# A change to a kernel

A Trainium2 kernel in Tile. Each change is traced through the code before it is run; then its result is given, and at the end why.

## The inputs

From the reference program:

~~~python
D_MODEL = 1024
BATCH = 1
SEQ = 512
DEPTH = 1
D_MIX = D_MODEL
W_CONF = D_MIX // 4
W_POOL = D_MIX // 4
W_SCONV = D_MIX // 4
W_ATTN = D_MIX - W_CONF - W_POOL - W_SCONV
CONF_WIDTH = 31
POOL_WINDOWS = (2, 4, 8, 16)
POOL_GROUP = W_POOL // len(POOL_WINDOWS)
SCONV_WIDTH = 3
ATTN_HEAD_DIM = 64
ATTN_HEADS = W_ATTN // ATTN_HEAD_DIM
ATTN_BLOCK = 128
SPLIT_SIZES = (W_CONF, W_CONF, W_POOL, W_SCONV, W_SCONV, W_SCONV, W_ATTN, W_ATTN, W_ATTN)
D_IN = sum(SPLIT_SIZES)
PEER_HEADS = 8
PEER_NKEYS = 128
PEER_EXPERTS = PEER_NKEYS * PEER_NKEYS
PEER_DKEY = 256
PEER_TOPK = 16
PEER_CHUNK = 128
DEEPNORM_ALPHA = (2 * DEPTH) ** 0.25
DEEPNORM_BETA = (8 * DEPTH) ** -0.25
LN_EPS = 1e-5
kernel_name = "hybrid_headgroup_peer_deepnorm"
_first_inputs = setup_inputs
_narrow_inputs = setup_inputs
~~~

The reference program's inputs, by name, type and shape:

~~~text
x: float32 [1, 512, 1024]
w_in: float32 [1, 1024, 2304]
conv_a_w: float32 [1, 31, 256]
conv_a_b: float32 [1, 256]
norm_a_g: float32 [1, 256]
norm_a_b: float32 [1, 256]
pool_w: float32 [1, 4, 64, 64]
pool_scale: float32 [1, 256]
conv_c_w: float32 [1, 3, 256]
w_out: float32 [1, 1024, 1024]
ln1_g: float32 [1, 1024]
ln1_b: float32 [1, 1024]
peer_wq: float32 [1, 1024, 2048]
peer_keys: float32 [1, 8, 2, 128, 128]
peer_u: float32 [1, 16384, 1024]
peer_v: float32 [1, 16384, 1024]
ln2_g: float32 [1, 1024]
ln2_b: float32 [1, 1024]
~~~

## The kernel

This version passes the check below. Parts that the changes do not touch are left out, as marked.

~~~python
from collections import deque
from contextlib import ExitStack
import numpy as np
import concourse.bass as bass
import concourse.tile as tile
from concourse import mybir
from concourse._compat import with_exitstack
F32 = mybir.dt.float32
FR = mybir.dt.float32r
F16 = mybir.dt.float16
BF = mybir.dt.bfloat16
I32 = mybir.dt.int32
U32 = mybir.dt.uint32
AF = mybir.ActivationFunctionType
OP = mybir.AluOpType
AX = mybir.AxisListType
PSUM = bass.MemoryType.PSUM
ALPHA = 2.0 ** 0.25
EPS = 1e-5
NEG = -1e30
T = 512
D = 1024
NI = 128
NB = T // 128
NH = 8
TOPK = 16
WINDOWS = (2, 4, 8, 16)
ROWLEN = [TOPK // (a + 1) for a in range(TOPK)]
START = np.concatenate([[0], np.cumsum(ROWLEN)[:-1]]).astype(np.float32)
NCAND = int(sum(ROWLEN))
ROWGROUPS = []
for _a in range(TOPK):
    if ROWGROUPS and ROWGROUPS[-1][2] == ROWLEN[_a]:
        ROWGROUPS[-1][1] += 1
    else:
        ROWGROUPS.append([_a, 1, ROWLEN[_a]])
SPT = 256
NU = SPT // 128
ND = T - SPT
GSCALE = 4096.0
SG = 32
TG = 512 // SG
NG = ND // TG
NQ = NI // SG
RB = 64
RAMP = 16
RFILL = 3
TFILL = (20, 12, 4, 2, 4)
NWARM = 11
GA = 3
NGAT = 8
EH = 16
SPW = (5, 3, 5)
SPB = (14, 30, 32)
GWIN = ((15, 31), (32, 62), (64, 94))
def constants():
    p = np.arange(128)
    ident = np.eye(128, dtype=np.float32)
    ntri = -(p[:, None] >= p[None, :]).astype(np.float32)
    mneg = (p[:, None] >= p[None, :]).astype(np.float32) * np.float32(NEG)
    nones = -np.ones((128, 128), np.float32)
    mean = np.full((128, 128), 1.0 / 256, np.float32)
    icnt = np.zeros((128, 2, 16), np.float32)
    for c in range(2):
        for h in range(2):
            icnt[64 * h:64 * h + 64, c, :] = 1.0 / np.minimum(np.arange(16) + 1, WINDOWS[2 * c + h])
    def rows(a):
        return np.broadcast_to(np.asarray(a, np.float32).reshape(1, -1), (128, np.size(a)))
    start = rows(np.repeat(START, TOPK))
    rank = rows(np.repeat(np.arange(TOPK), TOPK))
    dstart = rows(np.diff(START, prepend=0))
    iota = rows(np.repeat(np.arange(128), 4))
    parts = dict(ident=ident, ntri=ntri, mneg=mneg, nones=nones, mean=mean, icnt=icnt.reshape(128, 32),
                 dstart=dstart, start=start, rank=rank, iota=iota)
    where, o = {}, 0
    for k, a in parts.items():
        where[k] = (o, a.shape[1])
        o += a.shape[1]
    return np.ascontiguousarray(np.concatenate(list(parts.values()), axis=1)), where
CST, WHERE = constants()
NCS = WHERE["start"][0]
@with_exitstack
def hybrid_kernel(ctx, tc, cst, xT, x, w_in, conv_a, vec_a, pool_w, conv_c, w_out, ln,
                  wq, keysT, uT, u, v, out):
    nc = tc.nc
    act, dve, pe, pool, sp = nc.scalar, nc.vector, nc.tensor, nc.gpsimd, nc.sync
    ctx.enter_context(tc.manual_schedule())
    const = ctx.enter_context(tc.tile_pool(name="const", bufs=1))
    wts = ctx.enter_context(tc.tile_pool(name="wts", bufs=1))
    xtp = ctx.enter_context(tc.tile_pool(name="xtp", bufs=1))
    psw = ctx.enter_context(tc.tile_pool(name="psw", bufs=2, space=PSUM))
    dram = ctx.enter_context(tc.tile_pool(name="dram", bufs=1, space=bass.MemoryType.DRAM))
    def copy_act(o, i, scale=1.0):
        return act.activation(o, i, AF.Copy, scale=scale)
    def sub(o, a, b, eng=dve):
        eng.tensor_tensor(out=o, in0=a, in1=b, op=OP.subtract)
    def split(raw, hi, lo, eng=dve):
        copy_act(hi, raw)
        sub(lo, raw, hi.bitcast(F32), eng)
    def load_raw(src):
        raw = wts.tile([128, 8, 128], F32, name="wraw", bufs=3)
        sp.dma_start(raw, src)
        return raw
    def split_w(raw, eng=dve, where=wts, bufs=2):
        hi = where.tile([128, 8, 128], FR, name="whi", bufs=bufs)
        lo = where.tile([128, 8, 128], FR, name="wlo", bufs=bufs)
        split(raw, hi, lo, eng)
        return hi, lo
    def three_pass(ps, lhs, rhs, start, stop):
        (lh, ll), (rh, rl) = lhs, rhs
        pe.matmul(ps, lh, rh, start=start, stop=False)
        pe.matmul(ps, lh, rl, start=False, stop=False)
        pe.matmul(ps, ll, rh, start=False, stop=stop)
    def mm8(ps, w, xs, cols, ks=range(8)):
        for k in ks:
            three_pass(ps, (w[0][:, k, :], w[1][:, k, :]), (xs[0][:, k, cols], xs[1][:, k, cols]), k == 0, k == 7)
    ident = const.tile([128, 128], F32, name="ident")
    iota = const.tile([128, 128, 4], F16, name="iota")
    eps = const.tile([128, 1], F32, name="eps")
    one = const.tile([128, 1], F32, name="one")
    startc = const.tile([128, TOPK, TOPK], F16, name="startc")
    rankc = const.tile([128, TOPK, TOPK], F16, name="rankc")
    dstart = const.tile([128, TOPK], F32, name="dstart")
    i1T = const.tile([128, ND], F16, name="i1T")
    i2T = const.tile([128, ND], F16, name="i2T")
    gTh = const.tile([128, ND], F16, name="gTh")
    gTl = const.tile([128, ND], F16, name="gTl")
    x1Td = tuple(xtp.tile([128, 8, ND], FR, name=n) for n in ("x1Tdh", "x1Tdl"))
    x1s = [xtp.tile([128, D], F32, name=f"x1s{i}") for i in range(NU)]
    x1d = dram.tile([128, NB, D], F32, name="x1d")
    qctx = ctx.enter_context(ExitStack())
    qsp = qctx.enter_context(tc.tile_pool(name="qsp", bufs=2, side="right"))
    x1Ts = tuple(qsp.tile([128, 8, SPT], FR, name=n, bufs=1) for n in ("x1Tsh", "x1Tsl"))
    x1T = (x1Ts, x1Td)
    with ExitStack() as fctx:
        mx = fctx.enter_context(tc.tile_pool(name="mx", bufs=1))
        mixps = fctx.enter_context(ExitStack())
        fps = mixps.enter_context(tc.tile_pool(name="mps", bufs=1, space=PSUM))
        xh = mx.tile([128, 8, T], FR, name="bigh")
        xl = mx.tile([128, 8, T], FR, name="bigl")
        order = [2, 0, 12, 14, 16, 17, 3, 1, 13, 15, 4, 5, 10, 6, 11, 7, 8, 9]
        raws, splits = {}, {}
        def fetch(i):
            if i < len(order):
                raws[i] = load_raw(w_in[order[i]])
        def ready(i, eng=pool):
            if i in raws:
                splits[i] = split_w(raws.pop(i), eng)
        def ready_halves(i, eng):
            raw = raws.pop(i)
            splits[i] = [wts.tile([128, 8, 128], FR, name=n, bufs=2) for n in ("whi", "wlo")]
            for k in (slice(0, 4), slice(4, 8)):
                split(raw[:, k], *(t[:, k] for t in splits[i]), eng)
        xr = mx.tile([128, 8, T], F32, name="wo")
        def load_x(k):
            sp.dma_start(xr[:, k, :], xT[:, k, :])
        def split_x(k):
            split(xr[:, k, :], xh[:, k, :], xl[:, k, :])
        zero = mx.tile([128, T], BF, name="sp", bufs=1)
        dve.memset(zero, 0.0)
        wps = psw.tile([128, T], F32, name="w")
# ... lines 162 to 174 left out
        cva = mx.tile([128, 2, 31], F32, name="cva")
        sp.dma_start(cva, conv_a)
        va = mx.tile([128, 4, 2], F32, name="va")
        sp.dma_start(va, vec_a)
        cs = mx.tile([128, NCS], F32, name="cs")
        sp.dma_start(cs, cst[:, :NCS])
        cs2 = mx.tile([128, CST.shape[1] - NCS], F32, name="ab", bufs=1)
        sp.dma_start(cs2, cst[:, NCS:])
        cvc = mx.tile([128, 2, 3], F32, name="cvc")
        sp.dma_start(cvc, conv_c)
        pw = mx.tile([128, 2, 128], F32, name="pw")
        pool.memset(pw, 0.0)
        for g in range(4):
            h = 64 * (g % 2)
            sp.dma_start(pw[h:h + 64, g // 2, h:h + 64], pool_w[g])
        def cut(name):
            o, n = WHERE[name]
            return cs[:, o:o + n] if o < NCS else cs2[:, o - NCS:o - NCS + n]
        dve.memset(eps, EPS)
        dve.memset(one, 1.0)
        dve.tensor_copy(ident, cut("ident"))
        identb = mx.tile([128, 128], BF, name="identb")
        dve.tensor_copy(identb, cut("ident"))
        mneg = mx.tile([128, 128], BF, name="mneg")
# ... lines 199 to 202 left out
        dve.tensor_copy(dstart, cut("dstart"))
        ntri, nones, meanm = cut("ntri"), cut("nones"), cut("mean")
        tri = [mx.tile([128, 128], FR, name=n) for n in ("trir", "onesr")]
        for t, a in zip(tri, (ntri, nones)):
            dve.tensor_copy(t, a)
        icnt = cut("icnt").rearrange("p (c t) -> p c t", c=2)
        fills = deque()
        def soon(n, h):
            fills.insert(n, lambda: attn_p(h))
        def fill(n):
            for _ in range(n):
                if fills:
                    fills.popleft()()
        step = [0]
        begun = {}
        def begin(i):
            last = i == len(order) - 1
            ps = psw.tile([128, T], F32, name="w") if last else fps.tile([128, T], F32, name="b", bufs=3)
            mm8(ps, splits.pop(i), (xh, xl), slice(0, T))
            begun[i] = ps
        def project(n, consume):
            i = step[0]
            step[0] += 1
            if i not in begun:
                begin(i)
            ps = begun.pop(i)
            fetch(i + 3)
            fill(n)
            r = consume(ps)
            ready(i + 2)
            return r
        qT = mx.tile([128, 2, T], F32, name="qT")
        kvh = mx.tile([128, 4 * 2 * T + 64], F32, name="kvh")
# ... lines 236 to 238 left out
        def put(n, dst, c, scale=1.0):
            project(n, lambda ps: copy_act(dst[:, c, :], ps, scale=scale))
        def put_v(n, c):
            vT = mx.tile([128, T], F32, name="sg", bufs=2)
            project(n, lambda ps: copy_act(vT, ps))
            return vT
        def turn_v(c, vT):
            ps = psw.tile([128, NB, 128], F32, name="w")
            for b in range(NB):
                pe.transpose(ps[:, b, :], vT[:, 128 * b:128 * b + 128], ident)
            copy_act(vt[:, :, 128 * c:128 * c + 128], ps)
        OFF = [0, 512, 1024, 896]
        NK = [512, 384, 256, 128]
        att = {}
        def attn_z(h):
            c, hp = divmod(h, 2)
            rows = slice(64 * hp, 64 * hp + 64)
            z = fps.tile([128, 3 * 512], F32, name="z", bufs=1)
# ... lines 257 to 262 left out
            ab = mx.tile([128, 1280], F32, name="ab", bufs=1)
# ... lines 264 to 267 left out
        def attn_p(h):
            z, ab = att[h]
            s = mx.tile([128, 1280], F32, name="sp", bufs=1)
            dve.scalar_tensor_tensor(s, z[:, :1280], 0.0, ab, op0=OP.max, op1=OP.add)
            hi = mx.tile([128, 1280 - 128], FR, name="sh", bufs=1)
            lo = mx.tile([128, 1280 - 128], FR, name="ab", bufs=1)
            parts = [(s[:, :OFF[3]], slice(0, OFF[3])), (s[:, OFF[2]:1280], slice(OFF[3], 1280 - 128))]
            for raw, c in parts:
                copy_act(hi[:, c], raw)
            for raw, c in parts:
                sub(lo[:, c], raw, hi[:, c].bitcast(F32))
            att[h] = (z, s, hi, lo)
        def attn_s(h):
# ... lines 281 to 291 left out
            w = mx.tile([128, 1280], F32, name="ab", bufs=1)
            act.activation(w, z[:, :1280], AF.Exp)
            att[h] = w
        def attn_o(h):
# ... lines 296 to 298 left out
            if hp == 0:
                att["av"] = psw.tile([128, T], F32, name="w")
# ... lines 301 to 308 left out
        ua = mx.tile([128, 2, 30 + T], F32, name="ua")
        dve.memset(ua[:, :, :30], 0.0)
        hA = mx.tile([128, 2, T], F32, name="hA")
        def gate(n, c):
            sg = mx.tile([128, T], F32, name="sg", bufs=2)
            project(n, lambda ps: act.activation(sg, ps, AF.Sigmoid))
            return sg
        def times(dst, b):
            return lambda ps: dve.tensor_tensor(out=dst, in0=ps, in1=b, op=OP.mult)
        def value(n, c, sg):
            project(n, times(ua[:, c, 30:], sg))
            def tap(j):
                a = (hA, hB)[j % 2][:, c, :]
                src, w = ua[:, c, j:j + T], cva[:, c, j:j + 1]
                if j == 0:
                    dve.tensor_scalar(a, src, w, va[:, 0, c:c + 1], op0=OP.mult, op1=OP.add)
                elif j == 1:
                    dve.tensor_scalar(a, src, w, None, op0=OP.mult)
                else:
                    dve.scalar_tensor_tensor(a, src, w, a, op0=OP.mult, op1=OP.add)
# ... lines 329 to 331 left out
        ut = mx.tile([128, 2, 2 + T], F32, name="ut")
# ... lines 333 to 335 left out
        def short_value(n, c, g):
            project(n, times(ut[:, c, 2:], g))
            h = mx.tile([128, T], F32, name="h3", bufs=2)
            fills.append(lambda: dve.tensor_scalar(h, ut[:, c, 0:T], cvc[:, c, 0:1], None, op0=OP.mult))
            for j in range(1, 3):
                fills.append(lambda j=j: dve.scalar_tensor_tensor(h, ut[:, c, j:j + T], cvc[:, c, j:j + 1], h,
                                                                  op0=OP.mult, op1=OP.add))
            h3[c] = h
        def short_out(n, c):
            project(n, times(ut[:, c, 2:], h3[c]))
        L = 16 + T
        up, dn = slice(64, 128), slice(0, 64)
        pooled = mx.tile([128, 2, T], F32, name="pooled")
        def pool_in(n, c):
            p = mx.tile([128, L], F32, name="pp", bufs=2)
            pool.memset(p[:, :16], 0.0)
            project(n, lambda ps: copy_act(p[:, 16:], ps))
            sums = [kvh[:, 6 * T + L * i:6 * T + L * i + L] for i in range(2)]
            def dbl(dst, src, d, r):
                fills.append(lambda: dve.tensor_copy(dst[r, :d], src[r, :d]))
                fills.append(lambda: dve.tensor_tensor(out=dst[r, d:], in0=src[r, d:], in1=src[r, :L - d], op=OP.add))
            def finish(r, s, w):
                t16 = mx.tile([128, 16], F32, name="t16", bufs=2)
                fills.append(lambda: dve.scalar_tensor_tensor(pooled[r, c, 16:], s[r, 32:], 1.0 / w, p[r, 32:],
                                                              op0=OP.mult, op1=OP.subtract))
                fills.append(lambda: dve.tensor_tensor(out=t16[r], in0=s[r, 16:32], in1=icnt[r, c, :], op=OP.mult))
                fills.append(lambda: sub(pooled[r, c, :16], t16[r], p[r, 16:32]))
# ... lines 363 to 373 left out
        def pool_mix(c):
            pm = fps.tile([128, T], F32, name="b", bufs=3)
            pe.matmul(pm, pw[:, c, :], pooled[:, c, :], start=True, stop=True)
            act.activation(pooled[:, c, :], pm, AF.Copy, scale=va[:, 3, c:c + 1])
        wo = [mx.tile([128, 8, 512], F32, name=n) for n in ("wo", "wo1")]
# ... lines 379 to 418 left out
        pm = fps.tile([128, T], F32, name="b", bufs=3)
        for c in range(2):
            pe.matmul(pm, meanm, hA[:, c, :], start=c == 0, stop=c == 1)
        sq = [mx.tile([128, T], F32, name="sg", bufs=2) for c in range(2)]
# ... lines 423 to 425 left out
        ysp, wsp = {}, {}
        def y_split(k, y, hi, lo, eng=dve):
            copy_act(hi, y)
            sub(lo, y, hi.bitcast(F32), eng)
            ysp[k] = (hi, lo)
        def wo_split(k, eng=dve):
            raw = wo[0][:, k:k + 2, :]
            tiles = [wts.tile([128, 8, 128], FR, name=n, bufs=2).rearrange("p a c -> p (a c)").rearrange(
                "p (k c) -> p k c", k=2) for n in ("whi", "wlo")]
            split(raw, *tiles, eng)
            for i in range(2):
                wsp[k + i] = [t[:, i, :] for t in tiles]
        short_out(0, 0)
        attn_o(3)
        ylo = mx.tile([128, 2, T], FR, name="sh", bufs=1)
        for c in range(2):
            y_split(6 + c, qT[:, c, :], mx.tile([128, T], FR, name="pp", bufs=2), ylo[:, c, :], pool)
# ... lines 443 to 445 left out
        pv = fps.tile([128, T], F32, name="b", bufs=3)
        for c in range(2):
            pe.matmul(pv, meanm, sq[c], start=c == 0, stop=c == 1)
        rs = mx.tile([128, T], F32, name="h3", bufs=2)
        act.activation(rs, pv, AF.Sqrt, bias=eps)
        dve.reciprocal(rs, rs)
        short_out(0, 1)
        yh = mx.tile([128, 8, T], FR, name="bigh")
        ylo = mx.tile([128, 2, T], FR, name="ua")
# ... lines 455 to 461 left out
        fps = qctx.enter_context(tc.tile_pool(name="fps", bufs=1, space=PSUM))
        xb = mx.tile([128, 4, D], F32, name="bigl")
        lnr = [mx.tile([128, D], F32, name=n, bufs=1) for n in ("ab", "sp")]
# ... lines 465 to 472 left out
        first = [fps.tile([128, 512], F32, name="b", bufs=6) for _ in range(NB)]
        def mix_first(k):
            for b in range(NB):
                s = slice(128 * b, 128 * b + 128)
                three_pass(first[b], [y[:, s] for y in ysp[k]], wsp[k], k == korder[0], k == korder[-1])
        st = [mx.tile([128, 2, 6], F32, name="st", bufs=4) for _ in range(NB)]
        def add_half(b, hf, ps):
            cc = slice(512 * hf, 512 * hf + 512)
            r = xb[:, b, cc]
            dve.scalar_tensor_tensor(r, r, ALPHA, ps, op0=OP.mult, op1=OP.add)
            dve.bn_stats(st[b][:, hf, :], r)
# ... lines 484 to 490 left out
        for c in range(2):
            y_split(c, hA[:, c, :], yh[:, 4 + c, :], mx.tile([128, T], FR, name="sg", bufs=2))
# ... lines 493 to 495 left out
        wh = mx.tile([128, 8, 512], FR, name="kvh")
        wl = mx.tile([128, 8, 512], FR, name="wo")
# ... lines 498 to 504 left out
        def mix_second(b):
            s = slice(128 * b, 128 * b + 128)
            ps = fps.tile([128, 512], F32, name="b", bufs=6)
            for i, k in enumerate(korder):
                three_pass(ps, [y[:, s] for y in ysp[k]], (wh[:, k, :], wl[:, k, :]), i == 0, i == 7)
            add_half(b, 1, ps)
            mvs[b] = mx.tile([128, 2], F32, name="mv", bufs=2)
            dve.bn_aggr(mvs[b], st[b].rearrange("p a b -> p (a b)"))
        def mix_norm(b):
            r, mv = xb[:, b, :], mvs.pop(b)
            sd = mx.tile([128, 1], F32, name="sd", bufs=2)
            act.activation(sd, mv[:, 1:2], AF.Sqrt, bias=eps)
            dve.scalar_tensor_tensor(r, r, mv[:, 0:1], lnr[0], op0=OP.subtract, op1=OP.mult)
            dve.reciprocal(sd, sd)
            x1 = x1s[b] if b < NU else r
            dve.scalar_tensor_tensor(x1, r, sd, lnr[1], op0=OP.mult, op1=OP.add)
            x1t[b] = x1
        def turn_x(b):
            x1 = x1t.pop(b)
            for q in range(2):
                ps = fps.tile([128, 4, 128], F32, name="b", bufs=6)
# ... lines 526 to 535 left out
        def q_half(h, hf):
            if hf == 0:
                hq[h] = fps.tile([128, T], F32, name="b", bufs=6)
            cc = slice(256 * hf, 256 * hf + 256)
            mm8(hq[h][:, cc], hw[h], x1T[hf], slice(0, 256))
# ... lines 541 to 549 left out
    mp = ctx.enter_context(tc.tile_pool(name="mp", bufs=1))
    ring = mp.tile([128, RB, ND], F32, name="ring")
    idxs = [mp.tile([128, 128], I32, name=f"idx{i}") for i in range(NU)]
    gss = [mp.tile([128, 128], F32, name=f"gs{i}") for i in range(NU)]
    idxT = mp.tile([128, SPT], I32, name="idxT")
    usplit, uraw, gl = {}, {}, {}
    ucount = [0, 0]
    def u_load(b):
        while ucount[0] <= min(b, NI - 1):
            uraw[ucount[0]] = load_raw(uT[ucount[0]])
            ucount[0] += 1
    def u_split(b, eng=dve, *where):
        while ucount[1] <= min(b, NI - 1):
            usplit[ucount[1]] = split_w(uraw.pop(ucount[1]), eng, *where)
            ucount[1] += 1
    def h_part(b, ps, ks):
        mm8(ps, usplit[b], x1Td, slice(0, ND), ks)
        if ks[-1] == 7:
            usplit.pop(b)
            if b < RAMP:
                gl[b] = ring[:, SG + b, :]
            else:
                gl[b] = mp.tile([128, ND], F32, name="gl", bufs=2)
            act.activation(gl[b], ps, AF.Gelu_apprx_tanh)
    def h_psum():
        return psw.tile([128, 512], F32, name="w")[:, :ND]
    def h_block(b):
        h_part(b, h_psum(), range(8))
    ramp = [0, None, 0]
    extra = set()
    def ramp_split(*where):
        if ucount[1] < RAMP:
            u_load(ucount[1])
            u_split(ucount[1], pool, *where)
            u_load(ucount[1])
    def ramp_owed(n):
        while n and ramp[2]:
            ramp_split()
            ramp[2] -= 1
            n -= 1
    def ramp_fill(n, keep=False):
        for _ in range(n):
            b, k = divmod(ramp[0], 8)
            if b == ucount[1]:
                return
            if k == 0:
                ramp[1] = h_psum()
            h_part(b, ramp[1], [k])
            ramp[0] += 1
            if k == 7 and b not in extra:
                ramp[2] += 1
                if not keep:
                    ramp_owed(9)
    with ExitStack() as rctx:
        rt = rctx.enter_context(tc.tile_pool(name="rt", bufs=1, side="right"))
        keys = {}
        def keys_load(hp):
            if hp < 16:
                keys[hp] = rt.tile([128, 128], F32, name="keys", bufs=3)
                sp.dma_start(keys[hp], keysT[:, hp, :])
        for hp in range(3):
            keys_load(hp)
        bsA = rt.tile([128, NB, NH, TOPK], F32, name="bsA")
        i1A = rt.tile([128, NB, NH, TOPK], F32, name="i1A")
        i2A = rt.tile([128, NB, NH, TOPK], F32, name="i2A")
        pkz = [rt.tile([128, NB, TOPK + 1], F32, name=f"pkz{i}") for i in range(2)]
        i2z = [rt.tile([128, NB, TOPK + 1], F32, name=f"i2z{i}") for i in range(2)]
# ... lines 617 to 619 left out
        def scores(hp, q):
            ps = fps.tile([128, NB, 128], F32, name="b", bufs=6)
            for b in range(NB):
                pe.matmul(ps[:, b, :], q[:, 128 * b:128 * b + 128], keys[hp], start=True, stop=True)
            keys_load(hp + 3)
            sc = rt.tile([128, NB, 128], F32, name="sc", bufs=3)
            copy_act(sc, ps)
            return sc
        def top16(val, idx, src):
            for r8 in range(2):
                s8 = slice(8 * r8, 8 * r8 + 8)
                for b in range(NB):
                    dve.max(val[:, b, s8], src[:, b, :])
                for b in range(NB):
                    dve.max_index(idx[:, b, s8], val[:, b, s8], src[:, b, :])
                if r8 == 0:
                    for b in range(NB):
                        dve.match_replace(src[:, b, :], val[:, b, s8], src[:, b, :], -3e38)
        def route_a(hp, sc):
            h, half = divmod(hp, 2)
            if half == 0:
                tops[h] = (rt.tile([128, 2, NB, TOPK], F32, name="s_top", bufs=2),
                           rt.tile([128, 2, NB, TOPK], U32, name="i_top", bufs=2))
            s_top, i_top = tops[h]
            top16(s_top[:, half], i_top[:, half], sc)
            if half == 0:
                pool.tensor_scalar(pkz[h % 2][:, :, 1:], i_top[:, 0], 64.0, None, op0=OP.mult)
            else:
                pool.tensor_copy(i2z[h % 2][:, :, 1:], i_top[:, 1])
        def route_b(h):
            s_top, i_top = tops.pop(h)
            dl = rt.tile([128, 2, NB, TOPK], F32, name="dl", bufs=2)
            cand = rt.tile([128, NB, NCAND], F32, name="cand", bufs=2)
# ... lines 653 to 662 left out
        def lookup(val, table, delta, dt=F32):
            ge = rt.tile([128, NB, TOPK, TOPK], F16, name="ge", bufs=2)
            dve.tensor_tensor(out=ge, in0=val[:, :, None, :].to_broadcast([128, NB, TOPK, TOPK]),
                              in1=table[:, None].to_broadcast([128, NB, TOPK, TOPK]), op=OP.is_ge)
            pr = rt.tile([128, NB, TOPK, TOPK], dt, name="pr", bufs=2)
            pool.tensor_tensor(out=pr, in0=ge, in1=delta[:, :, :, None].to_broadcast([128, NB, TOPK, TOPK]), op=OP.mult)
            return pr
        def add_up(dst, pr):
            with nc.allow_low_precision(reason="whole numbers below 2**14"):
                dve.tensor_reduce(out=dst, in_=pr.rearrange("p t a s -> p t s a"), axis=AX.X, op=OP.add)
        def add_half(dst, pr):
            n = TOPK // 2
            while n:
                o = pr[:, :, :n] if n > 1 else dst[:, :, None]
                dve.tensor_tensor(out=o, in0=pr[:, :, :n], in1=pr[:, :, n:2 * n], op=OP.add)
                n //= 2
        def route_c(h, dl, cand):
            pos = rt.tile([128, NB, TOPK], U32, name="pos", bufs=2)
            top16(bsA[:, :, h, :], pos, cand)
            pf = rt.tile([128, NB, TOPK], F16, name="pf", bufs=2)
            dve.tensor_copy(pf, pos)
            return dl, pf, lookup(pf, startc, dl[:, 0])
        def route_d(h, dl, pf, pr):
            pki = rt.tile([128, NB, TOPK], I32, name="pki", bufs=2)
            add_up(pki, pr)
            sti = rt.tile([128, NB, TOPK], I32, name="sti", bufs=2)
            dve.tensor_scalar(sti, pki, 63, None, op0=OP.bitwise_and)
            i1i = rt.tile([128, NB, TOPK], I32, name="i1i", bufs=2)
            dve.tensor_scalar(i1i, pki, 6, None, op0=OP.logical_shift_right)
            bf = rt.tile([128, NB, TOPK], F16, name="bf", bufs=2)
            sub(bf, pf, sti)
            pool.tensor_copy(i1A[:, :, h, :], i1i)
            return lookup(bf, rankc, dl[:, 1], F16)
        def route_e(h, pr):
            add_half(i2A[:, :, h, :], pr)
        def wq_load(hp):
            if hp < 16:
                hraw[hp] = load_raw(wq[hp])
        def wq_split(hp):
            if hp < 16:
                hw[hp] = split_w(hraw.pop(hp), pool, rt, 3)
        def q_proj(hp):
            ps = fps.tile([128, T], F32, name="b", bufs=6)
            w = hw.pop(hp)
            for hf in range(2):
                mm8(ps[:, 256 * hf:256 * hf + 256], w, x1T[hf], slice(0, 256))
            q = rt.tile([128, T], F32, name="qs", bufs=2)
            copy_act(q, ps)
            return q
        def ramp_more(hp):
            if hp >= 14:
                extra.add(ucount[1])
                ramp_split(rt, 3)
            if hp < 16:
                ramp_fill(RFILL)
        sc, state, qs = {}, {}, {}
        for h in hps:
            q_half(h, 1)
            qs[h] = rt.tile([128, T], F32, name="qs", bufs=2)
# ... lines 722 to 726 left out
        for hp in hps:
            sc[hp] = scores(hp, qs.pop(hp))
        wq_split(3)
        ramp_split()
        route_a(0, sc.pop(0))
        for hp in range(2, 17):
            wq_split(hp + 2)
# ... lines 734 to 738 left out
            if hp > 2:
                ramp_more(hp)
            route_a(hp - 1, sc.pop(hp - 1))
            if hp < 16:
                sc[hp] = scores(hp, q)
            if hp % 2 == 0:
                h = hp // 2
                state[h - 1] = route_b(h - 1)
                if h > 1:
                    state[h - 2] = route_d(h - 2, *state[h - 2])
            else:
                h = hp // 2
                if h > 1:
                    route_e(h - 2, state.pop(h - 2))
                state[h - 1] = route_c(h - 1, *state[h - 1])
        ramp_fill(TFILL[0], True)
        gm = rt.tile([128, NB, 128], F32, name="sc", bufs=3)
# ... lines 756 to 758 left out
        sm = rt.tile([128, NB * NH], F32, name="sm")
        i1v = i1A.rearrange("p t h k -> p t (h k)")
        i2v = i2A.rearrange("p t h k -> p t (h k)")
        def turn(src):
            ps = fps.tile([128, T], F32, name="b", bufs=6)
            for b in range(SPT // 128, NB):
                pe.transpose(ps[:, 128 * b:128 * b + 128], src[:, b, :], ident)
            return ps[:, SPT:]
        state[7] = route_c(7, *state[7])
        ramp_fill(TFILL[1], True)
        ramp_owed(1)
        route_e(6, state.pop(6))
        sub(gh, bsv, bsv[:, :, 0:1].to_broadcast(every))
        act.activation(gh, gh, AF.Exp)
        state[7] = route_d(7, *state[7])
        ramp_owed(1)
        ramp_fill(TFILL[2], True)
        dve.tensor_reduce(out=sm, in_=gh, axis=AX.X, op=OP.add)
        dve.reciprocal(sm, sm)
        dve.tensor_tensor(out=gh, in0=gh, in1=sm[:, :, None].to_broadcast(every), op=OP.mult)
        ramp_owed(1)
        copy_act(i1T, turn(i1v))
        route_e(7, state.pop(7))
        gps = turn(gm)
        gf = rt.tile([128, NB, 128], F32, name="sc", bufs=3).rearrange("p t n -> p (t n)")[:, :ND]
        copy_act(gf, gps, scale=GSCALE)
        copy_act(gTh, gf)
        sub(gTl, gf, gTh)
# ... lines 787 to 790 left out
        ef = rt.tile([128, NU, 128], F32, name="ef")
        dve.scalar_tensor_tensor(ef, i1v[:, :NU, :], 128.0, i2v[:, :NU, :], op0=OP.mult, op1=OP.add)
        eps_ = fps.tile([128, T], F32, name="b", bufs=6)
# ... lines 794 to 799 left out
    def g_hot(q, tg, where, bufs):
        s = slice(tg * TG, tg * TG + TG)
        n4 = TG // 4
        def four(t):
            return t[:, s].rearrange("p (g f) -> p g f", f=4)[:, :, None, :]
        B = where.tile([128, n4, 128, 4], F16, name="ohB", bufs=bufs)
        A = where.tile([128, n4, SG, 4], F16, name="ohA", bufs=bufs)
        Ag = where.tile([128, n4, 2 * SG, 4], F16, name="ohAg", bufs=bufs)
        every = [128, n4, SG, 4]
        def hot_a():
            dve.tensor_tensor(out=A, in0=four(i1T).to_broadcast(every),
                              in1=iota[:, None, SG * q:SG * q + SG, :].to_broadcast(every), op=OP.is_equal)
        def hot_h():
            dve.tensor_tensor(out=Ag[:, :, :SG, :], in0=A, in1=four(gTh).to_broadcast(every), op=OP.mult)
        def hot_l():
            dve.tensor_tensor(out=Ag[:, :, SG:, :], in0=A, in1=four(gTl).to_broadcast(every), op=OP.mult)
        def hot_b():
            dve.tensor_tensor(out=B, in0=four(i2T).to_broadcast([128, n4, 128, 4]),
                              in1=iota[:, None].to_broadcast([128, n4, 128, 4]), op=OP.is_equal)
        return (hot_b, hot_a, hot_h, hot_l), (q, tg, B, Ag)
    def ring_parts(q):
        i = 0
        while i < SG:
            slot = (SG * q + i) % RB
            n = min(SG - i, RB - slot)
            yield i, slot, n
            i += n
    def g_token(q, tg, B, Ag, ps, t):
        g, f = divmod(t, 4)
        pe.matmul(ps[:, t, :], B[:, g, :, f], Ag[:, g, :SG, f], start=True, stop=False)
        pe.matmul(ps[:, t, :], B[:, g, :, f], Ag[:, g, SG:, f], start=False, stop=True)
    def g_out(q, tg, ps):
        for i, slot, n in ring_parts(q):
            copy_act(ring[:, slot:slot + n, tg * TG:tg * TG + TG].rearrange("p s t -> p t s"), ps[:, :, i:i + n])
    vraw, vsp, A2, af = {}, {}, {}, {}
    def v_load(b):
        if b < NI:
            vraw[b] = load_raw(v[128 * b:128 * b + 128, :].rearrange("p (a c) -> p a c", a=8))
    def v_split(b, eng=dve):
        if b < NI:
            if b < NI - 1:
                vh, vl = [mp2.tile([128, D], FR, name=n, bufs=2) for n in ("vh", "vl")]
            else:
                vh, vl = [wts.tile([128, 8, 128], FR, name=n, bufs=2).rearrange("p a c -> p (a c)") for n in ("whi", "wlo")]
            split(vraw.pop(b).rearrange("p a c -> p (a c)"), vh, vl, eng)
            vsp[b] = (vh, vl)
    def a_mul(b):
        if b < NI:
            af[b] = mp2.tile([128, ND], F32, name="af", bufs=2)
            dve.scalar_tensor_tensor(af[b], gl.pop(b), 1.0 / GSCALE, ring[:, b % RB, :], op0=OP.mult, op1=OP.mult)
    def a_high(b):
        if b < NI:
            A2[b] = mp2.tile([128, 2 * ND], FR, name="A2", bufs=2)
            copy_act(A2[b][:, :ND], af[b])
    def a_low(b):
        if b < NI:
            sub(A2[b][:, ND:], af.pop(b), A2[b][:, :ND].bitcast(F32))
    with tc.tile_pool(name="gps", bufs=4, space=PSUM) as gps, tc.tile_pool(name="gsb", bufs=1) as gsb:
        ahead = deque()
        NGH = 8 * RAMP - ramp[0] - 6
        for tg in range(NG + GA):
            if tg < NG:
                make, mm = g_hot(0, tg, gsb, GA + 1)
                for f in make:
                    f()
                ahead.append(mm)
            if tg == NG - 3:
                v_load(0)
                v_load(1)
            if tg >= GA:
                mm = ahead.popleft()
                ps = gps.tile([128, TG, SG], F32, name="g")
                for t in range(TG):
                    g_token(*mm, ps, t)
                g_out(*mm[:2], ps)
                ramp_fill((tg - GA + 1) * NGH // NG - (tg - GA) * NGH // NG)
    mp2 = ctx.enter_context(tc.tile_pool(name="mp2", bufs=1))
    dots = mp2.tile([128, 128], F32, name="dots")
    coef = mp2.tile([128, 128], F32, name="coef")
    coefT = mp2.tile([128, 4, 32], F32, name="coefT")
    expand = mp2.tile([128, 4, EH, 32], F32, name="expand")
    pacc = ctx.enter_context(tc.tile_pool(name="pacc", bufs=1, space=PSUM))
    tiles = [(t0, [pacc.tile([128, 512], F32, name=f"acc{t0}_{hf}") for hf in range(2)]) for t0 in range(SPT, T, 128)]
    facc = [pacc.tile([128, 512], F32, name=f"facc{hf}") for hf in range(2)]
    hbank, gbank = [psw.tile([128, 512], F32, name="w") for _ in range(2)]
    gats, gq, sparse = {}, deque(), deque()
    held = [0]
    def pull():
        while gq and held[0] < NGAT:
            kind, i, j = gq.popleft()
            t = mp2.tile([128, D], F32, name="gat", bufs=NGAT)
            table, idx = (u, idxs[i][:, j:j + 1]) if kind == "u" else (v, idxT[:, 128 * i + j:128 * i + j + 1])
            pool.indirect_dma_start(out=t, out_offset=None, in_=table,
                                    in_offset=bass.IndirectOffsetOnAxis(ap=idx, axis=0))
            gats[kind, i, j] = t
            held[0] += 1
    def sparse_u(i, j):
        t = gats.pop(("u", i, j))
        dve.scalar_tensor_tensor(t, t, 1.0, x1s[i], op0=OP.mult, op1=OP.mult, accum_out=dots[:, j:j + 1])
        held[0] -= 1
    def sparse_act(i):
        act.activation(coef, dots, AF.Gelu_apprx_tanh)
        dve.tensor_tensor(out=coef, in0=coef, in1=gss[i], op=OP.mult)
    def sparse_turn():
        ps = hbank[:, 256:384]
        pe.transpose(ps, coef, ident)
        copy_act(coefT.rearrange("p a b -> p (a b)"), ps)
    def sparse_expand(k):
        pool.memset(expand, 0.0)
        flat = expand.rearrange("p a b c -> p a (b c)")
        copy_act(flat[:, :, EH * k:EH * k + 33 * (EH - 1) + 1:33], coefT[:, :, EH * k:EH * k + EH])
    def sparse_v(i, r):
        ts = [gats.pop(("v", i, 32 * j + r)) for j in range(4)]
        for hf in range(2):
            for j in range(4):
                pe.matmul(facc[hf][32 * j:32 * j + 32, :], expand[:, j, r % EH, :], ts[j][:, 512 * hf:512 * hf + 512],
                          start=r == 0, stop=r == 31)
        held[0] -= 4
    fin = {}
    def finish_a(key, f, x1):
        fs = mp2.tile([128, 4], F32, name="fs", bufs=4)
        sums, mean, sd = fs[:, 0:2], fs[:, 2:3], fs[:, 3:4]
        for hf in range(2):
            cc = slice(512 * hf, 512 * hf + 512)
            dve.scalar_tensor_tensor(x1[:, cc], x1[:, cc], ALPHA, f[hf], op0=OP.mult, op1=OP.add,
                                     accum_out=sums[:, hf:hf + 1])
        dve.tensor_scalar(mean, sums[:, 0:1], sums[:, 1:2], -1.0 / D, op0=OP.add, op1=OP.mult)
        junk = mp2.tile([128, D], BF, name="junk", bufs=1)
        act.activation(junk, x1, AF.Square, bias=mean, accum_out=sd)
        fin[key] = (x1, mean, sd)
    def finish_s(key):
        sd = fin[key][-1]
        act.activation(sd, sd, AF.Sqrt, scale=1.0 / D, bias=eps)
    def finish_b(key):
        r, mean, sd = fin[key]
        dve.scalar_tensor_tensor(r, r, mean, lnp[0], op0=OP.add, op1=OP.mult)
    def finish_r(key):
        r, mean, sd = fin[key]
        dve.reciprocal(sd, sd)
    def finish_c(key, halves=(0, 1)):
        r, mean, sd = fin[key]
        for hf in halves:
            cc = slice(512 * hf, 512 * hf + 512)
            dve.scalar_tensor_tensor(r[:, cc], r[:, cc], sd, lnp[1][:, cc], op0=OP.mult, op1=OP.add)
            sp.dma_start(out[key:key + 128, cc], r[:, cc])
    def finish_d(key, halves=(0, 1)):
        r, mean, sd = fin[key]
        cc = slice(512 * halves[0], 512 * halves[-1] + 512)
        copy_act(r[:, cc], r[:, cc], scale=sd)
        for hf in halves:
            cc = slice(512 * hf, 512 * hf + 512)
            pool.tensor_tensor(out=r[:, cc], in0=r[:, cc], in1=lnp[1][:, cc], op=OP.add)
            sp.dma_start(out[key:key + 128, cc], r[:, cc])
    def add_u(i, j):
        gq.append(("u", i, j))
        sparse.append((1, lambda: sparse_u(i, j)))
    def add_v(i, r):
        for j in range(4):
            gq.append(("v", i, 32 * j + r))
        sparse.append((4, lambda: sparse_v(i, r)))
        if r == EH - 1:
            sparse.append((0, lambda: sparse_expand(1)))
    def add_act(i):
        sparse.append((0, lambda: sparse_act(i)))
    def add_turn():
        sparse.append((0, sparse_turn))
        sparse.append((0, lambda: sparse_expand(0)))
    for j in range(128):
        add_u(0, j)
# ... lines 969 to 973 left out
            add_turn()
        add_v(0, k)
    add_act(1)
    sparse.append((0, lambda: finish_a(0, facc, x1s[0])))
    for k in range(32):
        if k == 0:
            add_turn()
        add_v(1, k)
    sparse.append((0, lambda: finish_a(128, facc, x1s[1])))
    debt = [0]
    def work(n):
        debt[0] += n
        while sparse and debt[0] > 0:
            used, f = sparse.popleft()
            f()
            debt[0] -= used
            pull()
    quota = [SPW[0]] * SPB[0] + [SPW[1]] * (SPB[1] - SPB[0]) + [SPW[2]] * (SPB[2] - SPB[1])
    done, last = sum(quota), NI - 6 - len(quota)
    for i in range(last):
        quota.append((512 - done) * (i + 1) // last - (512 - done) * i // last)
    pull()
    v_split(0)
    a_mul(0)
    a_high(0)
    a_low(0)
    ramp_fill(100)
    groups = deque((q, tg) for q in range(1, NQ) for tg in range(NG))
    hot, ready_g, cur = deque(), deque(), [None, None, 0]
    def hot_next():
        if groups:
            make, mm = g_hot(*groups.popleft(), mp2, 2)
            hot.extend((mm[:2], f) for f in make)
            ready_g.append(mm)
    def hot_work(n):
        for _ in range(n):
            if hot:
                hot.popleft()[1]()
    owed = [0]
    def g_step():
        if owed[0] <= 0:
            return
        owed[0] -= 1
        if cur[0] is None:
            cur[0], cur[1], cur[2] = ready_g.popleft(), gbank.rearrange("p (t s) -> p t s", s=SG), 0
            while hot and hot[0][0] == cur[0][:2]:
                hot_work(1)
        g_token(*cur[0], cur[1], cur[2])
        cur[2] += 1
        if cur[2] == TG:
            g_out(*cur[0][:2], cur[1])
            cur[0] = None
            hot_next()
    window = {}
    for q, (lo, hi) in enumerate(GWIN, 1):
        for i in range(lo, hi):
            window[i] = ND * (i - lo + 1) // (hi - lo) - ND * (i - lo) // (hi - lo)
    def v_tile(b, i, slots):
        (vh, vl), a = vsp[b], A2[b]
        t0, acc = tiles[i]
        c = t0 - SPT
        lhs = (a[:, c:c + 128], a[:, ND + c:ND + c + 128])
        for hf in range(2):
            cc = slice(512 * hf, 512 * hf + 512)
            rhs = (vh[:, cc], vl[:, cc])
            for p, (x, y) in enumerate(((0, 0), (0, 1), (1, 0))):
                pe.matmul(acc[hf], lhs[x], rhs[y], start=b == 0 and p == 0, stop=b == NI - 1 and p == 2)
                slots()
    def h_run(b, slots):
        ps = hbank[:, :ND]
        (wh, wl) = usplit.pop(b)
        for k in range(8):
            for p, (w, x) in enumerate(((wh, 0), (wh, 1), (wl, 0))):
                pe.matmul(ps, w[:, k, :], x1Td[x][:, k, :], start=k == 0 and p == 0, stop=k == 7 and p == 2)
                slots()
        gl[b] = mp2.tile([128, ND], F32, name="gl", bufs=2)
        act.activation(gl[b], ps, AF.Gelu_apprx_tanh)
    hot_next()
    hot_next()
    for b in range(NI - 2):
        run_h = RAMP <= b + 1 < NI - 1
        n = window.get(b, 0)
        total = 36 if run_h else 12
        seen = [0, 0]
        def slots():
            seen[0] += 1
            k = n * seen[0] // total
            while seen[1] < k:
                seen[1] += 1
                owed[0] += 1
                g_step()
        if b + 2 >= RAMP:
            u_split(b + 2)
            u_load(b + 4)
        if not run_h:
            a_mul(b + 1)
        v_split(b + 1)
        v_load(b + 2)
        if n:
            hot_work(2)
        if b < len(quota):
            work(quota[b])
        if run_h:
            h_run(b + 1, slots)
            a_mul(b + 1)
        a_high(b + 1)
        if b == NI - 3:
            h_run(NI - 1, lambda: None)
        for i in range(len(tiles)):
            v_tile(b, i, slots)
            if i == 0:
                a_low(b + 1)
                if n:
                    hot_work(2)
        if b == NI - 6:
            work(1000)
    lnp = []
    for i in range(2):
        t = wts.tile([128, 8, 128], F32, name="wraw", bufs=3).rearrange("p a c -> p (a c)")
        sp.dma_start(t, ln[2 + i:3 + i, :].to_broadcast([128, D]))
        lnp.append(t)
    xres = []
    for i in range(len(tiles)):
        t = mp2.tile([128, D], F32, name="gat", bufs=NGAT)
        sp.dma_start(t, x1d[:, tiles[i][0] // 128, :])
        xres.append(t)
    a_mul(NI - 1)
    v_split(NI - 1)
    a_high(NI - 1)
    a_low(NI - 1)
    for key in (0, 128):
        finish_s(key)
        finish_b(key)
        finish_r(key)
        finish_d(key)
    t1, t2 = [t for t, acc in tiles]
    for i in range(2):
        for b in (NI - 2, NI - 1):
            v_tile(b, i, lambda: None)
        finish_a(tiles[i][0], tiles[i][1], xres[i])
        finish_s(tiles[i][0])
        finish_b(tiles[i][0])
    finish_r(t1)
    finish_c(t1, (1,))
    finish_d(t1, (0,))
    finish_r(t2)
    finish_c(t2)
def layout(inp):
# ... lines 1122 to 1132 left out
    r["w_out"] = g["w_out"][0]
    r["ln"] = np.concatenate([g[n] for n in ("ln1_g", "ln1_b", "ln2_g", "ln2_b")])
    r["wq"] = g["peer_wq"][0].reshape(8, 128, 16, 128).transpose(2, 1, 0, 3)
    r["keysT"] = g["peer_keys"][0].reshape(16, 128, 128).transpose(2, 0, 1)
    r["uT"] = g["peer_u"][0].reshape(128, 128, 8, 128).transpose(0, 3, 2, 1)
    r["u"] = g["peer_u"][0]
    r["v"] = g["peer_v"][0]
    return {k: np.ascontiguousarray(a) for k, a in r.items()}
def kernel(**inputs):
    import concourse.bacc as bacc
    from concourse.bass_utils import run_bass_kernel_spmd
    arrays = layout(inputs)
    nc = bacc.Bacc("TRN2", target_bir_lowering=False, num_devices=1)
    args = [nc.dram_tensor(f"in_{n}", a.shape, mybir.dt.from_np(a.dtype), kind="ExternalInput").ap()
            for n, a in arrays.items()]
    args.append(nc.dram_tensor("out_0", (T, D), F32, kind="ExternalOutput").ap())
    with tile.TileContext(nc) as tc:
        hybrid_kernel(tc, *args)
    r = run_bass_kernel_spmd(nc, [{f"in_{n}": a for n, a in arrays.items()}], core_ids=[0])
    return r.results[0]["out_0"].reshape(1, T, D)
~~~

## The check

Each version is built for the chip and then run in the instruction-level simulator with its race detector on. The run must end, and the outputs must be finite and agree with the reference within bounds. A version can fail by a data race, a semaphore race, a deadlock, NaN or inf, wrong values, a read of memory that it has not written, or a refusal by the build. The simulator fills memory that was never written with NaN and refuses most reads of bytes that still belong to an earlier tile. Tile gives a tile its slot at its first write; tiles of one tag take their slots in the order in which the code first writes them, while other ready work may be reordered; a deadlock over slots is found when the kernel is built. The race detector takes semaphore waits and drains, with what follows from them, as order. Queue order serves between TensorE's matmuls and transposes, except in the row-tile case below; on another engine it does not order a compute instruction's write after an earlier compute instruction's read, whatever the distance. It also counts as data races, when nothing orders them, two engines on one PSUM bank and 32-partition quadrant, reads included; two matmuls from different row tiles of one tiling mode into one bank and quadrant; and two Pool instructions in which different Q7 cores both read or both write the same 16 partitions, the cores being counted from each operand's start partition. A wait on an engine's compute instruction covers its earlier compute instructions. Most reads of SBUF or PSUM bytes last written under another tensor's name are refused, padding included.

## Change 1, to the kernel above

~~~diff
--- before.py
+++ after.py
@@ -42,17 +42,18 @@
 TG = 512 // SG
 NG = ND // TG
 NQ = NI // SG
-RB = 64
+RB = 56
 RAMP = 16
 RFILL = 3
 TFILL = (20, 12, 4, 2, 4)
 NWARM = 11
 GA = 3
-NGAT = 8
+NGAT = 9
 EH = 16
-SPW = (5, 3, 5)
-SPB = (14, 30, 32)
-GWIN = ((15, 31), (32, 62), (64, 94))
+NRAW = 3
+GWIN = ((14, 31), (38, 62), (70, 94))
+QUOTA = ((14, 5), (31, 3))
+GLAST = 6
 def constants():
     p = np.arange(128)
     ident = np.eye(128, dtype=np.float32)
@@ -98,7 +99,7 @@
         copy_act(hi, raw)
         sub(lo, raw, hi.bitcast(F32), eng)
     def load_raw(src):
-        raw = wts.tile([128, 8, 128], F32, name="wraw", bufs=3)
+        raw = wts.tile([128, 8, 128], F32, name="wraw", bufs=NRAW)
         sp.dma_start(raw, src)
         return raw
     def split_w(raw, eng=dve, where=wts, bufs=2):
@@ -834,7 +835,12 @@
     vraw, vsp, A2, af = {}, {}, {}, {}
     def v_load(b):
         if b < NI:
-            vraw[b] = load_raw(v[128 * b:128 * b + 128, :].rearrange("p (a c) -> p a c", a=8))
+            src = v[128 * b:128 * b + 128, :].rearrange("p (a c) -> p a c", a=8)
+            if b < 2:
+                vraw[b] = load_raw(src)
+            else:
+                vraw[b] = mp2.tile([128, 8, 128], F32, name="vraw", bufs=2)
+                sp.dma_start(vraw[b], src)
     def v_split(b, eng=dve):
         if b < NI:
             if b < NI - 1:
@@ -884,15 +890,23 @@
     hbank, gbank = [psw.tile([128, 512], F32, name="w") for _ in range(2)]
     gats, gq, sparse = {}, deque(), deque()
     held = [0]
+    lnp = []
+    def spare():
+        return mp2.tile([128, D], F32, name="gat", bufs=NGAT)
     def pull():
         while gq and held[0] < NGAT:
             kind, i, j = gq.popleft()
-            t = mp2.tile([128, D], F32, name="gat", bufs=NGAT)
+            t = spare()
+            gats[kind, i, j] = t
+            held[0] += 1
+            if kind == "l":
+                sp.dma_start(t, ln[2 + i:3 + i, :].to_broadcast([128, D]))
+                lnp.append(t)
+            if kind not in "uv":
+                continue
             table, idx = (u, idxs[i][:, j:j + 1]) if kind == "u" else (v, idxT[:, 128 * i + j:128 * i + j + 1])
             pool.indirect_dma_start(out=t, out_offset=None, in_=table,
                                     in_offset=bass.IndirectOffsetOnAxis(ap=idx, axis=0))
-            gats[kind, i, j] = t
-            held[0] += 1
     def sparse_u(i, j):
         t = gats.pop(("u", i, j))
         dve.scalar_tensor_tensor(t, t, 1.0, x1s[i], op0=OP.mult, op1=OP.mult, accum_out=dots[:, j:j + 1])
@@ -924,7 +938,11 @@
             dve.scalar_tensor_tensor(x1[:, cc], x1[:, cc], ALPHA, f[hf], op0=OP.mult, op1=OP.add,
                                      accum_out=sums[:, hf:hf + 1])
         dve.tensor_scalar(mean, sums[:, 0:1], sums[:, 1:2], -1.0 / D, op0=OP.add, op1=OP.mult)
-        junk = mp2.tile([128, D], BF, name="junk", bufs=1)
+        if ("s", key, 0) in gats:
+            junk = gats.pop(("s", key, 0))
+            held[0] -= 1
+        else:
+            junk = spare()
         act.activation(junk, x1, AF.Square, bias=mean, accum_out=sd)
         fin[key] = (x1, mean, sd)
     def finish_s(key):
@@ -974,60 +992,57 @@
             add_turn()
         add_v(0, k)
     add_act(1)
+    gq.append(("s", 0, 0))
     sparse.append((0, lambda: finish_a(0, facc, x1s[0])))
     for k in range(32):
         if k == 0:
             add_turn()
         add_v(1, k)
+    gq.append(("s", 128, 0))
     sparse.append((0, lambda: finish_a(128, facc, x1s[1])))
-    debt = [0]
-    def work(n):
-        debt[0] += n
+    gq.extend(("l", i, 0) for i in range(2))
+    for f in (finish_s, finish_b, finish_r, finish_d):
+        for key in (0, 128):
+            sparse.append((1, lambda f=f, key=key: f(key)))
+    quota = []
+    for end, n in QUOTA:
+        quota += [n] * (end - len(quota))
+    done, last = sum(quota), NI - GLAST - len(quota)
+    for i in range(last):
+        quota.append((512 - done) * (i + 1) // last - (512 - done) * i // last)
+    quota += [4] * (NI - len(quota))
+    debt = [0, 0, 0]
+    def work(b, share):
+        if b >= len(quota):
+            return
+        if debt[2] != b:
+            debt[1], debt[2] = 0, b
+        n = int(quota[b] * share + 1e-6)
+        debt[0] += n - debt[1]
+        debt[1] = n
         while sparse and debt[0] > 0:
             used, f = sparse.popleft()
             f()
             debt[0] -= used
             pull()
-    quota = [SPW[0]] * SPB[0] + [SPW[1]] * (SPB[1] - SPB[0]) + [SPW[2]] * (SPB[2] - SPB[1])
-    done, last = sum(quota), NI - 6 - len(quota)
-    for i in range(last):
-        quota.append((512 - done) * (i + 1) // last - (512 - done) * i // last)
     pull()
+    v_load(2)
     v_split(0)
     a_mul(0)
     a_high(0)
     a_low(0)
     ramp_fill(100)
-    groups = deque((q, tg) for q in range(1, NQ) for tg in range(NG))
-    hot, ready_g, cur = deque(), deque(), [None, None, 0]
-    def hot_next():
-        if groups:
-            make, mm = g_hot(*groups.popleft(), mp2, 2)
-            hot.extend((mm[:2], f) for f in make)
-            ready_g.append(mm)
-    def hot_work(n):
-        for _ in range(n):
-            if hot:
-                hot.popleft()[1]()
-    owed = [0]
-    def g_step():
-        if owed[0] <= 0:
-            return
-        owed[0] -= 1
-        if cur[0] is None:
-            cur[0], cur[1], cur[2] = ready_g.popleft(), gbank.rearrange("p (t s) -> p t s", s=SG), 0
-            while hot and hot[0][0] == cur[0][:2]:
-                hot_work(1)
-        g_token(*cur[0], cur[1], cur[2])
-        cur[2] += 1
-        if cur[2] == TG:
-            g_out(*cur[0][:2], cur[1])
-            cur[0] = None
-            hot_next()
-    window = {}
+    plan = {}
     for q, (lo, hi) in enumerate(GWIN, 1):
-        for i in range(lo, hi):
-            window[i] = ND * (i - lo + 1) // (hi - lo) - ND * (i - lo) // (hi - lo)
+        for tg in range(NG):
+            plan.setdefault(lo + (hi - lo) * tg // NG, []).append((q, tg))
+    ready_g, filled = {}, []
+    def hot_all(b):
+        for q, tg in plan.get(b, ()):
+            make, mm = g_hot(q, tg, mp2, 2)
+            for f in make:
+                f()
+            ready_g[b] = mm
     def v_tile(b, i, slots):
         (vh, vl), a = vsp[b], A2[b]
         t0, acc = tiles[i]
@@ -1048,64 +1063,57 @@
                 slots()
         gl[b] = mp2.tile([128, ND], F32, name="gl", bufs=2)
         act.activation(gl[b], ps, AF.Gelu_apprx_tanh)
-    hot_next()
-    hot_next()
+    hot_all(0)
     for b in range(NI - 2):
         run_h = RAMP <= b + 1 < NI - 1
-        n = window.get(b, 0)
+        mm = ready_g.pop(b, None)
         total = 36 if run_h else 12
+        wait = 6 if run_h else 2
         seen = [0, 0]
+        gps = gbank.rearrange("p (t s) -> p t s", s=SG)
         def slots():
+            if not mm:
+                return
             seen[0] += 1
-            k = n * seen[0] // total
+            k = TG * max(seen[0] - wait, 0) // (total - wait)
             while seen[1] < k:
+                g_token(*mm, gps, seen[1])
                 seen[1] += 1
-                owed[0] += 1
-                g_step()
         if b + 2 >= RAMP:
             u_split(b + 2)
             u_load(b + 4)
-        if not run_h:
-            a_mul(b + 1)
+        work(b, 0.25)
         v_split(b + 1)
-        v_load(b + 2)
-        if n:
-            hot_work(2)
-        if b < len(quota):
-            work(quota[b])
+        v_load(b + 3)
+        if filled:
+            g_out(*filled.pop()[:2], gps)
+        work(b, 0.5)
+        hot_all(b + 1)
         if run_h:
             h_run(b + 1, slots)
-            a_mul(b + 1)
+        work(b, 0.75)
+        a_mul(b + 1)
         a_high(b + 1)
+        work(b, 1.0)
         if b == NI - 3:
             h_run(NI - 1, lambda: None)
         for i in range(len(tiles)):
             v_tile(b, i, slots)
             if i == 0:
                 a_low(b + 1)
-                if n:
-                    hot_work(2)
-        if b == NI - 6:
-            work(1000)
-    lnp = []
-    for i in range(2):
-        t = wts.tile([128, 8, 128], F32, name="wraw", bufs=3).rearrange("p a c -> p (a c)")
-        sp.dma_start(t, ln[2 + i:3 + i, :].to_broadcast([128, D]))
-        lnp.append(t)
+        if mm:
+            filled.append(mm)
+    while sparse:
+        sparse.popleft()[1]()
     xres = []
     for i in range(len(tiles)):
-        t = mp2.tile([128, D], F32, name="gat", bufs=NGAT)
+        t = spare()
         sp.dma_start(t, x1d[:, tiles[i][0] // 128, :])
         xres.append(t)
     a_mul(NI - 1)
     v_split(NI - 1)
     a_high(NI - 1)
     a_low(NI - 1)
-    for key in (0, 128):
-        finish_s(key)
-        finish_b(key)
-        finish_r(key)
-        finish_d(key)
     t1, t2 = [t for t, acc in tiles]
     for i in range(2):
         for b in (NI - 2, NI - 1):
~~~

### Trace

**Step 1: the diff in order.**
- Constants: `RB` 64 to 56 (slots of `ring`), `NGAT` 8 to 9 (tag `gat`), other values for `GWIN`, and new `NRAW`, `QUOTA` and `GLAST`.
- `load_raw`: tag `wraw` still has 3 buffers.
- `v_load`: blocks from 2 on go to a new tag `vraw`, bufs 2, in `mp2`.
- `pull`: kinds "s" (reserved scratch) and "l" (LayerNorm rows, SP DMA) share `gat`.
- `finish_a`: `junk` becomes a `gat` tile in F32.
- The sparse queue gains eight finish steps, and `work(b, share)` runs four times per block.
- G work: `plan` and `hot_all` replace the deques. One token group per block goes to `gbank`, and `g_out` follows one block later.
- `a_mul(b + 1)` always follows `h_run`. The tail blocks for `lnp` and keys 0 and 128 are removed.

**Step 2: plan and ring, q=1.** TG=16, NG=16, SG=32. `lo + (hi - lo) * tg // NG` with (14,31) gives 14, 15, ..., 29, one group per block. `ring_parts(1)` yields slot 32 n 24, then slot 0 n 8. Ramp results sit in `ring[:, SG + b, :]`, slots 32 to 47, inside 56. Does `g_out` overwrite gl[15] in slot 47? The first `g_out` comes at b=15, while `a_mul(15)` is issued in b=14; Tile turns that read and the later write into a wait. Slots 0 to 7 were read by b=6. The last `g_out` is at b=30, and `a_mul(32)` comes at b=31.

**Step 3: q=2 and q=3.** q=2: 64%56=8, so slots 8 to 39. The plan gives 38, 39, 41, ..., 60, all distinct. The first `g_out` is at b=39, and old block 39 was read by `a_mul(39)` in b=38. The last is at b=61, before `a_mul(64)` at b=63. q=3: slot 40 n 16, then slot 0 n 16, over blocks 40 to 55 and 56 to 71. The first `g_out` is at b=71, and `a_mul(71)` ran in b=70. The last is at b=93, before `a_mul(96)` at b=95. The margin is zero blocks in both places, yet the order holds.

**Step 4: are all 16 tokens issued?** With `run_h` there are 24 slots from `h_run` and 12 from two `v_tile` calls: 36, and 16*30//30=16. At b=14 `run_h` is false: total 12, wait 2, 16*10//10=16. A middle call, seen=21 of 36, gives 16*15//30=8. In b=15 `filled.pop()` is copied out before `h_run` writes `gbank` again. Two groups never share one key of `ready_g`, so none is lost. `gps` is rebound each block to the same bank view.

**Step 5: PSUM bits.** Each `g_token` is a start matmul and its stop matmul in adjacent issue order. The Trainium skill, on PSUM, says a first matmul clears the bits of the whole bank in its quadrants; no other group in `gbank` is open then. The `hbank` group lies in another bank. `sparse_turn` uses `hbank[:, 256:384]`, but every `work` call stands before or after an `h_run`, never inside its accumulation. Banks: four acc, two facc, two psw, eight in all.

**Step 6: hot tiles.** `hot_all(b + 1)` writes second copies of ohB and ohAg while those of b await tokens: two live, bufs 2. Those of b-1 had their last read in block b-1. `hot_all(0)` finds nothing, and b=13 builds the group for 14.

**Step 7: raw tiles.** `v_load(2)` comes before the loop. b=0: `v_split(1)` (a `wraw` tile), `v_load(3)`, so 2 and 3 are live. b=1: `v_split(2)` pops before `v_load(4)`. b=124 loads 127, and it is split after the loop. For `wraw`, v0, v1 and one u during the ramp make three; at b=14 u 17 and 18 are live. Two `vraw` buffers suffice.

**Step 8: gat slots and order.** Could the unwritten "s" tile deadlock? It is reserved in `held`, and at most eight others are held when `finish_a` writes it, so a slot comes free from earlier code. Later gathers are written before it, which is code order. `gq` holds s0 before the v entries of tile 1, and `sparse` has `finish_a(0)` at the same place, so consumers meet entries in pull order. After `finish_a(128)` all earlier entries are consumed, so the pull has fetched both "l" tiles, and `lnp[0]` and `lnp[1]` exist before `finish_b`. "l" is never released: two lnp tiles, two xres and one junk make five of nine. The left-out lines 969 to 973 cannot be judged.

**Step 9: work counts.** 14*5+17*3=121; last=128-6-31=91 blocks bring the sum to 512, equal to 256 u units plus 64*4 v units. From b=122 four units per block cover the eight steps, and `while sparse` drains any rest. At b=0 quota 5 gives n=1, 2, 3, 5, so the increments are 1, 1, 1, 2. `debt[1]` resets when b changes. The lambda binds `f=f, key=key`.

**Step 10: space in bytes per partition.** Growth: gat 4096, vraw 8192, junk -2048, ring -8192, net +2048.
- const: 512+1024+64+512+512+64+2048=4736.
- wts: 12288+16384=28672.
- xtp: 16384+8192=24576.
- mp: ring 57344, idxs, gss and idxT 3072, gl 2048, total 62464.
- mp2: dots, coef, coefT and expand 9728; gat 36864; vh and vl 16384; vraw 8192; af 2048; A2 4096; fs 128; hot 14336; total 91776.

The sum is 212224. The Trainium skill, on SBUF, gives about 208 KiB usable. It fits by about 600 bytes. Earlier phases only shrink with `ring`.

**Step 11: operands of moved work.** `junk` in F32 SBUF is a legal ScalarE output, and nobody reads it. `finish_d` puts a tensor_tensor on Pool with SBUF operands only. fs has four buffers for four keys. x1s[0] has its last gather product before `finish_a(0)`. In `finish_c` and `finish_d` the DMA to `out` follows its producer by a Tile wait. gl: `a_mul(126)` pops before `h_run(127)` allocates, and 127 is read after the loop. At the end A2 holds 126 and 127 and the tag vh holds 126, with 125 already used.

**Step 12: weighing.** No fault was found. The riskiest new access is the `g_out` of q=3 at b=71 over slot 15, closed by `a_mul(b + 1)` at b=70, which reads block 71 first. Next comes the space total, closed with about 600 bytes left. The forecast is that the version builds and agrees with the reference.

Verdict before the run: it passes the check (chance of passing: 86 in 100).

### Result

The version passed the check. It also gave the right result on a Trainium2 chip.

## Why change 1 passed

A near version deadlocked:

~~~text
DeadlockException: Deadlock detected!
Tile gat_13225 (needed by I-13226, InstActivation from kernel.py::933) is waiting for a slot of tag 'gat' (without tag= or offset=, a tile's tag is its name) of pool 'mp2' (bufs=9); all of that tag's slots are held by gat_12968, gat_13051, gat_13060, gat_13084, gat_13095, gat_13158, gat_13162, gat_13166, gat_13170.
Tile vraw_13340 (needed by I-13341, InstDMACopy from kernel.py::843) is waiting for a slot of tag 'vraw' (without tag= or offset=, a tile's tag is its name) of pool 'mp2' (bufs=2); all of that tag's slots are held by vraw_13092, vraw_13215.
[cut]
~~~

From that version to this one (the hunks that bear on the fault; one other is left out):

~~~diff
--- before.py
+++ after.py
@@ -891,13 +891,21 @@
     gats, gq, sparse = {}, deque(), deque()
     held = [0]
+    lnp = []
+    def spare():
+        return mp2.tile([128, D], F32, name="gat", bufs=NGAT)
     def pull():
         while gq and held[0] < NGAT:
             kind, i, j = gq.popleft()
-            t = mp2.tile([128, D], F32, name="gat", bufs=NGAT)
+            t = spare()
+            gats[kind, i, j] = t
+            held[0] += 1
+            if kind == "l":
+                sp.dma_start(t, ln[2 + i:3 + i, :].to_broadcast([128, D]))
+                lnp.append(t)
+            if kind not in "uv":
+                continue
             table, idx = (u, idxs[i][:, j:j + 1]) if kind == "u" else (v, idxT[:, 128 * i + j:128 * i + j + 1])
             pool.indirect_dma_start(out=t, out_offset=None, in_=table,
                                     in_offset=bass.IndirectOffsetOnAxis(ap=idx, axis=0))
-            gats[kind, i, j] = t
-            held[0] += 1
     def sparse_u(i, j):
         t = gats.pop(("u", i, j))
@@ -931,5 +939,10 @@
                                      accum_out=sums[:, hf:hf + 1])
         dve.tensor_scalar(mean, sums[:, 0:1], sums[:, 1:2], -1.0 / D, op0=OP.add, op1=OP.mult)
-        act.activation(spare(), x1, AF.Square, bias=mean, accum_out=sd)
+        if ("s", key, 0) in gats:
+            junk = gats.pop(("s", key, 0))
+            held[0] -= 1
+        else:
+            junk = spare()
+        act.activation(junk, x1, AF.Square, bias=mean, accum_out=sd)
         fin[key] = (x1, mean, sd)
     def finish_s(key):
@@ -980,4 +993,5 @@
         add_v(0, k)
     add_act(1)
+    gq.append(("s", 0, 0))
     sparse.append((0, lambda: finish_a(0, facc, x1s[0])))
     for k in range(32):
~~~

The easiest place to break was the Square output in `finish_a(0, ...)`. It needs a `gat` slot while `pull` has already fetched rows of tile 1, whose readers stand later in the code.

The near version wrote `act.activation(spare(), x1, AF.Square, bias=mean, accum_out=sd)` with no entry in `held`. Since `held[0] < NGAT` let nine gathers be out, the tenth tile found no slot. The message says this: `gat_13225`, needed by the InstActivation I-13226, waits while nine `gat` tiles hold all slots of bufs=9. Its line, `kernel.py::933`, is the Square line of the near version by the hunk header. It does not say for which key or what the nine tiles are; by the order of `gq` and `sparse` the key is 0 and they are `v` gathers of tile 1, since none are left to fetch before key 128. Their matmuls into `facc` follow that `finish_a` in the code. The wait of `vraw_13340` is likely a consequence.

Here `gq.append(("s", 0, 0))` stands before those gathers. `pull` counts it with `held[0] += 1` and issues nothing for it, so at most eight gathers are out when `junk` is first written. `held[0] -= 1` comes in `finish_a`, and the next `pull` only after `f()` has returned.

The kernel before the change used a separate `junk` tag.

The trace in hindsight. The forecast was right. Step 8 decided it: it asked whether the reserved "s" tile could deadlock, and closed it with `held` and eight other tiles. Step 12 ranked the `g_out` of q=3 and the space total as riskiest and left out the slot reservation, which is where the near version fell. The pass settles the doubts of steps 3, 7 and 10: ring overwrite order, `vraw` with two buffers, and the space total with about 600 bytes left. Step 8 set aside left-out lines 969 to 973 without guessing.

To carry over. When a scratch tile moves into a tag whose slots a prefetch loop fills up to its own counter, check that the counter also reserves the scratch slot before any gather whose reader comes later in the code.
